# A change to a kernel

A Trainium2 kernel in Tile. Each change is traced through the code before it is run; then its result is given, and at the end why.

## The inputs

From the reference program:

~~~python
D_MODEL = 2048
BATCH = 1
SEQ = 256
DEPTH = 1
CHUNK = 64
GLA_HEADS = 4
GLA_DK = 128
GLA_DV = 256
GLA_QK = GLA_HEADS * GLA_DK
GLA_V = GLA_HEADS * GLA_DV
GLA_LORA = 16
GLA_TAU = 16.0
RWKV_HEADS = 16
RWKV_HD = 64
RWKV_W = RWKV_HEADS * RWKV_HD
DECAY_LORA = 96
AAA_LORA = 96
GATE_LORA = 256
GN_EPS = 64e-5
N_BRANCH = 2
D_FF = 5632
NORM_EPS = 1e-6
GLA_SPLITS = (GLA_QK, GLA_QK, GLA_V, GLA_V, GLA_LORA)
GLA_IN = 2 * GLA_QK + 2 * GLA_V + GLA_LORA
RWKV_SPLITS = (RWKV_W, RWKV_W, RWKV_W, DECAY_LORA, AAA_LORA, GATE_LORA)
RWKV_IN = 3 * RWKV_W + DECAY_LORA + AAA_LORA + GATE_LORA
D_IN = GLA_IN + RWKV_IN + N_BRANCH * D_MODEL
BRANCH_IN = GLA_V + RWKV_W
kernel_name = "hybrid_gla_rwkv7_macaron_block"
_first_inputs = setup_inputs
_narrow_inputs = setup_inputs
~~~

The reference program's inputs, by name, type and shape:

~~~text
x: float32 [1, 256, 2048]
ffn1_norm: float32 [1, 2048]
ffn1_wg: float32 [1, 2048, 5632]
ffn1_wu: float32 [1, 2048, 5632]
ffn1_wd: float32 [1, 5632, 2048]
mix_norm: float32 [1, 2048]
w_in: float32 [1, 2048, 10704]
gla_w_a2: float32 [1, 16, 512]
gla_b_a: float32 [1, 512]
gla_gn_w: float32 [1, 256]
rwkv_mu: float32 [1, 3520]
rwkv_w0: float32 [1, 1024]
rwkv_w_w2: float32 [1, 96, 1024]
rwkv_a0: float32 [1, 1024]
rwkv_w_a2: float32 [1, 96, 1024]
rwkv_w_g2: float32 [1, 256, 1024]
rwkv_k_k: float32 [1, 1024]
rwkv_k_a: float32 [1, 1024]
rwkv_r_k: float32 [1, 16, 64]
rwkv_lnx_w: float32 [1, 1024]
rwkv_lnx_b: float32 [1, 1024]
gate_b: float32 [1, 4096]
w_branch: float32 [1, 2048, 2048]
w_out: float32 [1, 2048, 2048]
ffn2_norm: float32 [1, 2048]
ffn2_wg: float32 [1, 2048, 5632]
ffn2_wu: float32 [1, 2048, 5632]
ffn2_wd: float32 [1, 5632, 2048]
final_norm: float32 [2048]
~~~

## The kernel

This version passes the check below.

~~~python
import math
from contextlib import ExitStack, contextmanager
import numpy as np
import concourse.bacc as bacc
import concourse.bass as bass
import concourse.tile as tile
from concourse import mybir
from concourse._compat import with_exitstack
from concourse.bass_utils import run_bass_kernel_spmd
F32 = mybir.dt.float32
F32R = mybir.dt.float32r
U8 = mybir.dt.uint8
AF = mybir.ActivationFunctionType
ALU = mybir.AluOpType
AX = mybir.AxisListType
P = 128
SEQ = 256
D = 2048
D_FF = 5632
CH = 64
NB = 512
NT = SEQ // P
EPS = 1e-6
GN_EPS = 64e-5
DECAY = math.exp(-0.5)
Q_OFF, K_OFF, V_OFF, R_OFF, A_OFF = 0, 512, 1024, 2048, 3072
RR_OFF, RK_OFF, RV_OFF, LORA_OFF, GATE_OFF = 3088, 4112, 5136, 6160, 6608
C_ID, C_ME, C_MO, C_MI, C_EYE, C_BLK, C_SCAN, C_SEL = 0, 128, 192, 256, 320, 384, 512, 1024
C_MSK = 1026
C_N = C_MSK + 12 * 64
LEVELS = (1, 2, 4, 8, 16, 32)
R_F1, R_MIX, R_F2, R_W0, R_A0, R_KK, R_KA, R_RK = 0, 16, 32, 48, 56, 64, 72, 80
R_MUR, R_MUK, R_BA, R_MUW, R_MUA, R_MUG = 88, 96, 104, 108, 109, 110
R_N = 112
def constants():
    c = np.zeros((P, C_N), np.float32)
    i = np.arange(P)
    s = i % CH
    t = np.arange(CH)
    c[:, C_ID:C_ID + P] = np.eye(P)
    strict = (s[:, None] < t[None, :]).astype(np.float32)
    low = (i < CH)[:, None]
    c[:, C_ME:C_ME + CH] = np.where(low, -strict, strict)
    c[:, C_MO:C_MO + CH] = np.where(low, strict, -strict)
    c[:, C_MI:C_MI + CH] = s[:, None] <= t[None, :]
    c[:, C_EYE:C_EYE + CH] = s[:, None] == t[None, :]
    c[:, C_BLK:C_BLK + P] = (i[:, None] // CH) == (i[None, :] // CH)
    c[:, C_SCAN:C_SCAN + 512] = (np.arange(512) % CH != 0)[None, :]
    c[:, C_SEL:C_SEL + 2] = (i[:, None] // CH) == np.arange(2)[None, :]
    for n, w in enumerate(LEVELS):
        same = (s[:, None] // (2 * w)) == (t[None, :] // (2 * w))
        row = same & ((s[:, None] // w) % 2 == 1) & ((t[None, :] // w) % 2 == 0)
        col = same & ((s[:, None] // w) % 2 == 0) & ((t[None, :] // w) % 2 == 1)
        c[:, C_MSK + 2 * n * CH:C_MSK + (2 * n + 1) * CH] = row
        c[:, C_MSK + (2 * n + 1) * CH:C_MSK + (2 * n + 2) * CH] = col
    return c
@with_exitstack
def block_kernel(ctx, tc, A, out, dbg=None):
    nc = tc.nc
    PSUM, DRAM = bass.MemoryType.PSUM, bass.MemoryType.DRAM
    const = ctx.enter_context(tc.tile_pool(name="const", bufs=1))
    actp = ctx.enter_context(tc.tile_pool(name="actp", bufs=1))
    small = ctx.enter_context(tc.tile_pool(name="small", bufs=4))
    tiny = ctx.enter_context(tc.tile_pool(name="tiny", bufs=4))
    dram = ctx.enter_context(tc.tile_pool(name="dram", bufs=1, space=DRAM))
    pmm = ctx.enter_context(tc.tile_pool(name="pmm", bufs=4, space=PSUM))
    psm = ctx.enter_context(tc.tile_pool(name="psm", bufs=4, space=PSUM))
    cnt = [0]
    def nm(s):
        cnt[0] += 1
        return f"{s}_{cnt[0]}"
    def mk(pool, shape, tag, dtype=F32, bufs=None):
        return pool.tile(shape, dtype, tag=tag, name=nm(tag), bufs=bufs)
    def h2(shape):
        return mk(small, shape, "h2")
    def tn(shape, tag, bufs=2):
        return mk(tiny, shape, tag, bufs=bufs)
    def pst(shape):
        return mk(psm, shape, "ps")
    def tap(name, ap):
        if dbg and name in dbg:
            nc.sync.dma_start(dbg[name], ap)
    @contextmanager
    def phase(name):
        with tc.tile_pool(name=name, bufs=1, reuse_waits="tile") as pool:
            yield pool
    def mm(*args, **kw):
        tc.keep_in_program_order(nc.tensor.matmul(*args, **kw))
    def tr(*args):
        tc.keep_in_program_order(nc.tensor.transpose(*args))
    now, side = [0.0], []
    def later(gen, delay=0.0):
        side.append([now[0] + delay, len(side), gen])
    def step(task):
        wait = next(task[2], None)
        if wait is None:
            side.remove(task)
        else:
            task[0] = max(task[0], now[0] - 3.0) + wait
    def tick(us):
        now[0] += us
        for task in sorted(side, key=lambda a: a[0]):
            if task[0] <= now[0]:
                step(task)
    def drain(until=None):
        while side and not (until and until()):
            step(min(side, key=lambda a: a[0]))
    cst = const.tile([P, C_MSK], F32, name="cst")
    msk = const.tile([P, 2 * len(LEVELS), CH], U8, name="msk")
    vec = const.tile([P, R_N], F32, name="vec")
    nc.sync.dma_start(cst[:, 0:P], A["c_f32"][:, 0:P])
    ident = cst[:, C_ID:C_ID + P]
    eye = cst[:, C_EYE:C_EYE + CH]
    blk = cst[:, C_BLK:C_BLK + P]
    scanm = cst[:, C_SCAN:C_SCAN + 512]
    mu = A["rwkv_mu"][0]
    def vectors():
        rows = h2([P, P])
        nc.gpsimd.memset(rows, 0.0)
        for r0, src in (
            (R_F1, A["ffn1_norm"][0]),
            (R_MIX, A["mix_norm"][0]),
            (R_F2, A["ffn2_norm"][0]),
            (R_W0, A["rwkv_w0"][0]),
            (R_A0, A["rwkv_a0"][0]),
            (R_KK, A["rwkv_k_k"][0]),
            (R_KA, A["rwkv_k_a"][0]),
            (R_RK, A["rwkv_r_k"][0].rearrange("h d -> (h d)")),
            (R_MUR, mu[0:1024]),
            (R_MUK, mu[1024:2048]),
            (R_BA, A["gla_b_a"][0]),
            (R_MUG, mu[3264:3520]),
        ):
            v = src.rearrange("(r c) -> r c", c=P)
            nc.gpsimd.dma_start(rows[r0:r0 + v.shape[0], :], v)
        nc.gpsimd.dma_start(rows[R_MUW:R_MUW + 2, 0:96], mu[3072:3264].rearrange("(r c) -> r c", c=96))
        pv = pst([P, P])
        tr(pv[:, 0:R_N], rows[0:R_N, :], ident[0:R_N, 0:R_N])
        nc.vector.tensor_copy(vec, pv[:, 0:R_N])
    def col(r, n=P):
        return vec[0:n, r:r + 1]
    wpool = {}
    def wload(parts, width):
        raw = mk(wpool["pool"], [P, 4, NB], "raw", bufs=wpool["raw"])
        for src, off, n in parts:
            nc.sync.dma_start(raw[:, :, off:off + n], src.rearrange("(k p) n -> p k n", p=P))
        res = []
        for h in range(2):
            hi = mk(wpool["pool"], [P, 2, NB], "hi", F32R, wpool["split"])
            lo = mk(wpool["pool"], [P, 2, NB], "lo", F32R, wpool["split"])
            src = raw[:, 2 * h:2 * h + 2, 0:width]
            with tc.high_priority():
                nc.scalar.copy(hi[:, :, 0:width], src)
                nc.vector.tensor_sub(lo[:, :, 0:width], src, hi.bitcast(F32)[:, :, 0:width])
            for k in range(2):
                res.append((hi[:, k, 0:width], lo[:, k, 0:width]))
        return res
    def linear(xhl, nk, wsrc, width=NB):
        ps = [mk(pmm, [P, NB], "pm") for _ in range(NT)]
        for kg in range(nk // 4):
            for j, (hi, lo) in enumerate(wload(wsrc(kg * 4 * P), width)):
                kt = 4 * kg + j
                for t in range(NT):
                    xh, xl = xhl(kt, t)
                    o = ps[t][:, 0:width]
                    mm(o, xh, hi, start=kt == 0, stop=False)
                    mm(o, xh, lo, start=False, stop=False)
                    mm(o, xl, hi, start=False, stop=kt == nk - 1)
                tick(6 * width / 2400)
        return ps
    def cols(w, c0, n=NB):
        return lambda r0: [(w[r0:r0 + 4 * P, c0:c0 + n], 0, n)]
    def rsqrt(dst, ss, scale, eps):
        v = tn(list(ss.shape), "rsv")
        h = tn(list(ss.shape), "rsh")
        nc.vector.tensor_scalar(v, ss, scale, eps, ALU.mult, ALU.add)
        nc.gpsimd.memset(h, -0.5)
        nc.gpsimd.tensor_tensor(dst, v, h, ALU.pow)
    def split(hi, lo, src):
        nc.scalar.copy(hi, src)
        nc.vector.tensor_sub(lo, src, hi.bitcast(F32))
    class Normed:
        def __init__(self, x, g0):
            self.x, self.g0, self.done = x, g0, 0
            self.part = tn([P, NT, 4], "part")
            self.rinv = tn([P, NT], "rinv")
            if g0 is not None:
                self.xh = mk(actp, [P, D // P, SEQ], "xh", F32R)
                self.xl = mk(actp, [P, D // P, SEQ], "xl", F32R)
        def stats(self, c):
            for t in range(NT):
                sq = h2([P, NB])
                nc.scalar.activation(sq, self.x[:, t, c * NB:(c + 1) * NB], AF.Square,
                                     accum_out=self.part[:, t, c:c + 1])
            if c == 3:
                ss = tn([P, NT], "ss")
                nc.vector.tensor_reduce(ss, self.part, AX.X, ALU.add)
                rsqrt(self.rinv, ss, 1.0 / D, EPS)
        def block(self, c):
            x, xh, xl = self.x, self.xh, self.xl
            for kt in range(4 * c, 4 * c + 4, 2):
                yield 1.0
                ps = pst([P, 2, SEQ])
                for j in range(2):
                    for t in range(NT):
                        tr(ps[:, j, t * P:(t + 1) * P], x[:, t, (kt + j) * P:(kt + j + 1) * P], ident)
                for j in range(2):
                    g = col(self.g0 + kt + j)
                    nc.scalar.activation(xh[:, kt + j, :], ps[:, j, :], AF.Copy, scale=g)
                    nc.vector.scalar_tensor_tensor(
                        xl[:, kt + j, :], ps[:, j, :], g, xh.bitcast(F32)[:, kt + j, :], ALU.mult, ALU.subtract)
            self.stats(c)
            self.done += 1
        def __call__(self, kt, t):
            drain(lambda: self.done > kt // 4)
            return self.xh[:, kt, t * P:(t + 1) * P], self.xl[:, kt, t * P:(t + 1) * P]
    def transposed(srcs, hi, lo):
        for t in range(NT):
            yield 2.0
            ps = pst([P, 4, P])
            for j in range(4):
                tr(ps[:, j, :], srcs[t][:, j * P:(j + 1) * P], ident)
            split(hi[:, :, t * P:(t + 1) * P], lo[:, :, t * P:(t + 1) * P], ps)
    def of(tiles):
        def get(kt, t):
            drain(lambda: len(tiles) > kt // 4)
            hi, lo = tiles[kt // 4]
            return hi[:, kt % 4, t * P:(t + 1) * P], lo[:, kt % 4, t * P:(t + 1) * P]
        return get
    def ffn(pool, x, xT, wg, wu, wd, then):
        for b0, nb in ((0, 4), (4, 4), (8, 3)):
            hid = []
            def hidden(hs):
                hi, lo = mk(pool, [P, 4, SEQ], "hid", F32R, 12), mk(pool, [P, 4, SEQ], "hid", F32R, 12)
                yield from transposed(hs, hi, lo)
                hid.append((hi, lo))
            for b in range(b0, b0 + nb):
                pg = linear(xT, 16, cols(wg, b * NB))
                pu = linear(xT, 16, cols(wu, b * NB))
                hs = []
                for t in range(NT):
                    s = h2([P, NB])
                    nc.scalar.activation(s, pg[t], AF.Silu, scale=xT.rinv[:, t:t + 1])
                    nc.vector.scalar_tensor_tensor(s, pu[t], xT.rinv[:, t:t + 1], s, ALU.mult, ALU.mult)
                    hs.append(s)
                later(hidden(hs))
            xhl = of(hid)
            for c in range(D // NB):
                pd = linear(xhl, 4 * nb, cols(wd[b0 * NB:(b0 + nb) * NB], c * NB))
                for t in range(NT):
                    xs = x[:, t, c * NB:(c + 1) * NB]
                    nc.vector.scalar_tensor_tensor(xs, pd[t], 0.5, xs, ALU.mult, ALU.add)
                if b0 == 8:
                    then(c)
    xd = dram.tile([P, NT, D], F32, name="xd")
    with phase("f1") as f1:
        wpool.update(pool=f1, raw=4, split=5)
        x = mk(f1, [P, NT, D], "x")
        for h in range(4):
            for t in range(NT):
                hs = slice(h * NB, (h + 1) * NB)
                nc.sync.dma_start(x[:, t, hs], A["x"][0, t * P:(t + 1) * P, hs])
        vectors()
        n1 = Normed(x, R_F1)
        for c in range(4):
            later(n1.block(c))
        n2 = []
        def to_mixer(c):
            if not n2:
                n2.append(Normed(x, R_MIX))
            later(n2[0].block(c), 1.5)
        ffn(f1, x, n1, A["ffn1_wg"][0], A["ffn1_wu"][0], A["ffn1_wd"][0], to_mixer)
        nc.gpsimd.dma_start(cst[:, P:C_MSK], A["c_f32"][:, P:C_MSK])
        mf = mk(f1, [P, 2 * len(LEVELS), CH], "hid", F32, 12)
        nc.gpsimd.dma_start(mf.rearrange("p a b -> p (a b)"), A["c_f32"][:, C_MSK:C_N])
        nc.vector.tensor_copy(msk, mf)
        tap("x1", x)
        nc.gpsimd.dma_start(xd, x)
        xT = n2[0]
        rinv = xT.rinv
        w_in = A["w_in"][0]
        def lora_cols(r0):
            return [(w_in[r0:r0 + 4 * P, A_OFF:A_OFF + 16], 0, 16),
                    (w_in[r0:r0 + 4 * P, LORA_OFF:LORA_OFF + 448], 16, 448)]
        lora_ps = linear(xT, 16, lora_cols, 464)
    mixer = ExitStack()
    mw = mixer.enter_context(phase("mw"))
    wpool.update(pool=mw, raw=3, split=3)
    mg = mixer.enter_context(phase("mg"))
    def ot():
        return mk(mg, [P, 4, SEQ], "ot", F32R, 6)
    def rowscaled(ps, width=NB):
        res = []
        for t in range(NT):
            s = h2([P, NB])
            nc.scalar.activation(s[:, 0:width], ps[t][:, 0:width], AF.Copy, scale=rinv[:, t:t + 1])
            res.append(s)
        return res
    def chan_major(dsts, srcs, scale=1.0):
        for t in range(NT):
            yield 2.0
            ps = pst([P, 4, P])
            for j in range(4):
                tr(ps[:, j, :], srcs[t][:, j * P:(j + 1) * P], ident)
            j = 0
            for d in dsts:
                n = d.shape[1]
                nc.scalar.mul(d[:, :, t * P:(t + 1) * P], ps[:, j:j + n, :], scale)
                j += n
    def shifted(d, p, m, n=P):
        nc.vector.tensor_sub(d[0:n, 1:SEQ], p[0:n, 0:SEQ - 1], p[0:n, 1:SEQ])
        nc.vector.tensor_scalar(d[0:n, 0:1], p[0:n, 0:1], -1.0, None, ALU.mult)
        nc.vector.scalar_tensor_tensor(p[0:n], d[0:n], m, p[0:n], ALU.mult, ALU.add)
    lora = const.tile([P, 4, SEQ], F32, name="lora")
    gla_a = tn([16, SEQ], "gla_a", 1)
    w_lo, a_lo, g_lo = lora[0:96, 0, :], lora[0:96, 1, :], lora[:, 2:4, :]
    def low_rank(tok):
        for t in range(NT):
            yield 2.0
            ps = pst([P, 4, P])
            psa = pst([P, P])
            tr(ps[0:96, 0, :], tok[t][:, 16:112], ident)
            tr(ps[0:96, 1, :], tok[t][:, 112:208], ident)
            tr(ps[:, 2, :], tok[t][:, 208:336], ident)
            tr(ps[:, 3, :], tok[t][:, 336:464], ident)
            tr(psa[0:16, :], tok[t][:, 0:16], ident)
            ts = slice(t * P, (t + 1) * P)
            nc.scalar.copy(lora[0:96, 0:2, ts], ps[0:96, 0:2, :])
            nc.scalar.copy(lora[:, 2:4, ts], ps[:, 2:4, :])
            nc.scalar.copy(gla_a[:, ts], psa[0:16, :])
        for j, (r, n) in enumerate(((R_MUW, 96), (R_MUA, 96), (R_MUG, P), (R_MUG + 1, P))):
            shifted(h2([P, SEQ]), lora[:, j, :], col(r, n), n)
        nc.scalar.activation(w_lo, w_lo, AF.Tanh)
        nc.scalar.activation(g_lo, g_lo, AF.Sigmoid)
        tap("lora", lora)
    later(low_rank(rowscaled(lora_ps, 464)))
    oglaT = []
    gpx = ExitStack()
    gp = gpx.enter_context(phase("gla"))
    def g1(shape, tag, bufs=1):
        return mk(gp, shape, tag, F32, bufs)
    gk, gq, kdec = g1([P, 4, SEQ], "gk"), g1([P, 4, SEQ], "gq"), g1([P, NT, 4, P], "kdec")
    la, mn = g1([P, 4, SEQ], "la"), g1([P, 4, SEQ], "mn")
    et, gss, gri = g1([P, 16], "et"), g1([P, 8], "gss"), g1([P, 8], "gri")
    wa2, gnw = g1([16, 512], "wa2"), g1([P, 256], "gnw")
    nc.gpsimd.dma_start(wa2, A["gla_w_a2"][0])
    nc.gpsimd.dma_start(gnw, A["gla_gn_w"][0].partition_broadcast(P))
    gv, gr, og = [], [], []
    def gla_keys(tok):
        yield from chan_major([gk], tok)
        for hp in range(2):
            yield 1.0
            ps = pst([P, 2, SEQ])
            for j in range(2):
                h = 2 * hp + j
                mm(ps[:, j, :], wa2[:, h * P:(h + 1) * P], gla_a, start=True, stop=True)
                b = col(R_BA + h)
                nc.scalar.activation(la[:, h, :], ps[:, j, :], AF.Abs, bias=b)
                nc.vector.tensor_scalar(mn[:, h, :], ps[:, j, :], b, 0.0, ALU.add, ALU.min)
        nc.scalar.activation(la, la, AF.Exp, scale=-1.0)
        nc.vector.tensor_scalar(la, la, 1.0, None, ALU.add)
        nc.scalar.activation(la, la, AF.Ln)
        nc.vector.tensor_sub(mn, mn, la)
        for hp in range(2):
            hs = slice(2 * hp, 2 * hp + 2)
            nc.vector.tensor_tensor_scan(la[:, hs, :].rearrange("p h t -> p (h t)"), scanm,
                                         mn[:, hs, :].rearrange("p h t -> p (h t)"), 0.0, ALU.mult, ALU.add)
        cum4 = la.rearrange("p h (c s) -> p (h c) s", s=CH)
        nc.scalar.activation(et, cum4[:, :, CH - 1], AF.Exp, scale=1.0 / 16)
        mn4 = mn.rearrange("p h (c s) -> p (h c) s", s=CH)
        nc.vector.tensor_sub(mn4, cum4[:, :, CH - 1:CH].to_broadcast([P, 16, CH]), cum4)
        nc.scalar.activation(mn, mn, AF.Exp, scale=1.0 / 16)
        nc.vector.tensor_mul(gk, gk, mn)
        yield 18.0
        for t in range(NT):
            ps = pst([P, 4, P])
            for h in range(4):
                tr(ps[:, h, :], gk[:, h, t * P:(t + 1) * P], ident)
            nc.scalar.copy(kdec[:, t], ps)
            yield 1.0
    def gla_out():
        og.extend(g1([P, NT, NB], "og", 2) for _ in range(2))
        state = None
        for c in range(4):
            t, r0 = c // 2, (c % 2) * CH
            new = g1([P, 4, 256], "gst", 2)
            for hp in range(2):
                yield 1.0
                ps = pst([P, 2, 256])
                for j in range(2):
                    h = 2 * hp + j
                    mm(ps[:, j, :], kdec[r0:r0 + CH, t, h, :], gv[hp][r0:r0 + CH, t, j * 256:(j + 1) * 256],
                       start=True, stop=True)
                if state is None:
                    nc.scalar.copy(new[:, 2 * hp:2 * hp + 2, :], ps)
                else:
                    for j in range(2):
                        h = 2 * hp + j
                        nc.vector.scalar_tensor_tensor(new[:, h, :], state[:, h, :], et[:, 4 * h + c:4 * h + c + 1],
                                                       ps[:, j, :], ALU.mult, ALU.add)
            state = new
            yield 1.0
            for hp in range(2):
                yield 1.0
                ps = pst([P, 2, 256])
                for j in range(2):
                    h = 2 * hp + j
                    mm(ps[r0:r0 + CH, j, :], gq[:, h, c * CH:(c + 1) * CH], state[:, h, :], start=True, stop=True)
                nc.vector.tensor_copy(og[hp][r0:r0 + CH, t, :].rearrange("p (j v) -> p j v", j=2), ps[r0:r0 + CH])
        tap("gla_o0", og[0])
        each = [(hp, t, j, 4 * hp + 2 * t + j, slice(j * 256, (j + 1) * 256))
                for hp in range(2) for t in range(NT) for j in range(2)]
        for hp, t, j, i, cs in each:
            nc.scalar.activation(h2([P, 256]), og[hp][:, t, cs], AF.Square, accum_out=gss[:, i:i + 1])
        rsqrt(gri, gss, 1.0 / 256, EPS)
        for hp, t, j, i, cs in each:
            nc.vector.scalar_tensor_tensor(og[hp][:, t, cs], og[hp][:, t, cs], gri[:, i:i + 1], gnw, ALU.mult, ALU.mult)
    def gla_gated():
        for hp in range(2):
            nc.vector.tensor_mul(og[hp], og[hp], gr[hp])
            hi, lo = ot(), ot()
            yield from transposed([og[hp][:, t, :] for t in range(NT)], hi, lo)
            oglaT.append((hi, lo))
        tap("gla_T0", oglaT[0][0].bitcast(F32))
    later(gla_keys(rowscaled(linear(xT, 16, cols(w_in, K_OFF)))))
    later(chan_major([gq], rowscaled(linear(xT, 16, cols(w_in, Q_OFF))), 128 ** -0.5))
    for res, off, func in ((gv, V_OFF, AF.Copy), (gr, R_OFF, AF.Silu)):
        for i in range(2):
            ps = linear(xT, 16, cols(w_in, off + i * NB))
            v = g1([P, NT, NB], "gvr", 4)
            for t in range(NT):
                nc.scalar.activation(v[:, t, :], ps[t], func, scale=rinv[:, t:t + 1])
            res.append(v)
        if res is gv:
            later(gla_out(), 2.0)
    drain()
    for _ in gla_gated():
        pass
    E, O = slice(0, CH), slice(CH, P)
    ROWS = (E, O)
    orwT = []
    def c4(a):
        return a.rearrange("p (c s) -> p c s", s=CH)
    def bc(a, n=4):
        return a.unsqueeze(1).to_broadcast([a.shape[0], n, a.shape[1]])
    def rt(shape, tag, bufs=2, dtype=F32):
        return mk(rw, shape, tag, dtype, bufs)
    half = []
    def rwkv_in(hh):
        rk = [rt([P, 2, SEQ], "rkr", 6) for _ in range(2)]
        later(chan_major(rk, rowscaled(linear(xT, 16, cols(w_in, RK_OFF + hh * NB)))))
        rr = [rt([P, 2, SEQ], "rkr", 6) for _ in range(2)]
        later(chan_major(rr, rowscaled(linear(xT, 16, cols(w_in, RR_OFF + hh * NB)))))
        ps = linear(xT, 16, cols(w_in, RV_OFF + hh * NB))
        rv, vp = rt([P, NT, NB], "rv"), [rt([P, NB], "vp", 2) for _ in range(NT)]
        for t in range(NT):
            nc.scalar.activation(rv[:, t, :], ps[t], AF.Copy, scale=rinv[:, t:t + 1])
        nc.vector.memset(vp[0][0:1, :], 0.0)
        for t in range(NT):
            nc.gpsimd.dma_start(vp[t][1:P, :], rv[0:P - 1, t, :])
        nc.gpsimd.dma_start(vp[1][0:1, :], rv[P - 1:P, 0, :])
        muv = rt([P, NB], "muv", 1)
        nc.gpsimd.dma_start(muv, mu[2048 + hh * NB:2048 + (hh + 1) * NB].partition_broadcast(P))
        for t in range(NT):
            nc.vector.tensor_sub(vp[t], vp[t], rv[:, t, :])
            nc.vector.tensor_mul(vp[t], vp[t], muv)
        for t in range(NT):
            nc.vector.tensor_add(rv[:, t, :], rv[:, t, :], vp[t])
        tap(f"rv{hh}", rv)
        half.append((rk, rr, rv, ot(), ot()))
    def lane(first):
        for p in range(first, 8, 2):
            while len(half) <= p // 4:
                yield 1.0
            rk, rr, rv, hi, lo = half[p // 4]
            pl = p % 4
            yield from pair(p // 4, pl, rk[pl // 2][:, pl % 2, :], rr[pl // 2][:, pl % 2, :], rv, hi, lo)
            finished.append(p)
            if all(i in finished for i in range(4 * (p // 4), 4 * (p // 4) + 4)):
                orwT.append((hi, lo))
    finished = []
    W = 1.9
    def pair(hh, pl, rk, rr, rv, hi, lo):
        p = 4 * hh + pl
        ch = slice(p * P, (p + 1) * P)
        ww, wa, wg2 = rt([96, P], "ww"), rt([96, P], "wa"), rt([P, 2, P], "wg2")
        nc.gpsimd.dma_start(ww, A["rwkv_w_w2"][0][:, ch])
        nc.gpsimd.dma_start(wa, A["rwkv_w_a2"][0][:, ch])
        nc.gpsimd.dma_start(wg2, A["rwkv_w_g2"][0][:, ch].rearrange("(k p) n -> p k n", p=P))
        lns = []
        for name in ("rwkv_lnx_w", "rwkv_lnx_b"):
            ln = rt([P, CH], name)
            v = A[name][0][ch].rearrange("(e d) -> e d", d=CH)
            for e in range(2):
                nc.gpsimd.dma_start(ln[ROWS[1 - e]], v[e, :].partition_broadcast(CH))
            lns.append(ln)
        def et_(tag):
            return rt([P, SEQ], tag, 1)
        shifted(rt([P, SEQ], "sh", 1), rk, col(R_MUK + p))
        shifted(rt([P, SEQ], "sh", 1), rr, col(R_MUR + p))
        kk, rn = et_("kk"), et_("rn")
        nc.vector.tensor_scalar(kk, rk, col(R_KK + p), None, ALU.mult)
        nc.scalar.activation(rn, kk, AF.Square)
        yield 2 * W
        ps = pst([P, 2, SEQ])
        mm(ps[:, 0, :], ww, w_lo, start=True, stop=True)
        mm(ps[:, 1, :], wa, a_lo, start=True, stop=True)
        psn = pst([P, SEQ])
        mm(psn, blk, rn, start=True, stop=True)
        pt, at, pi = et_("pt"), et_("at"), et_("pi")
        nc.scalar.activation(pt, ps[:, 0, :], AF.Sigmoid, bias=col(R_W0 + p))
        nc.scalar.activation(at, ps[:, 1, :], AF.Sigmoid, bias=col(R_A0 + p))
        nc.vector.tensor_scalar(rn, psn, 1e-24, None, ALU.max)
        nc.scalar.activation(rn, rn, AF.Sqrt)
        nc.vector.tensor_tensor_scan(pi, scanm[:, 0:SEQ], pt, 0.0, ALU.mult, ALU.add)
        nc.vector.reciprocal(rn, rn)
        nc.scalar.activation(pt, pi, AF.Exp, scale=-DECAY)
        nc.scalar.activation(pi, pi, AF.Exp, scale=DECAY)
        pc = rt([P, 4], "pc")
        nc.vector.tensor_copy(pc, c4(pt)[:, :, CH - 1])
        nc.vector.tensor_mul(kk, kk, rn)
        nc.vector.tensor_scalar(rn, at, -1.0, col(R_KA + p), ALU.add, ALU.mult)
        nc.vector.scalar_tensor_tensor(rk, rn, 1.0, rk, ALU.add, ALU.mult)
        nc.vector.tensor_mul(at, at, kk)
        nc.vector.scalar_tensor_tensor(rn, rr, col(R_RK + p), rk, ALU.mult, ALU.mult)
        tap(f"kk{p}", kk)
        tap(f"km{p}", rk)
        tap(f"pt{p}", pt)
        kr = rt([P, 4, 2, CH], "kr")
        bk = rt([P, 4, 2, CH], "bk")
        for e, r in enumerate(ROWS):
            nc.vector.tensor_mul(kr[r, :, 1 - e, :], c4(rr)[r], c4(pt)[r])
            nc.vector.tensor_mul(kr[r, :, e, 1:CH], c4(kk)[r, :, 1:CH], c4(pt)[r, :, 0:CH - 1])
            nc.vector.tensor_copy(kr[r, :, e, 0:1], c4(kk)[r, :, 0:1])
            nc.vector.tensor_mul(bk[r, :, e, :], c4(at)[r], c4(pi)[r])
            nc.vector.tensor_mul(bk[r, :, 1 - e, :], c4(rk)[r], c4(pi)[r])
        uv = rt([P, 2, 4, CH], "uv")
        for e in range(2):
            for par in range(2):
                src = rv[par * CH:(par + 1) * CH, :, pl * P + e * CH:pl * P + (e + 1) * CH]
                nc.gpsimd.dma_start(uv[ROWS[1 - e], e, :, :].rearrange("s (t r) d -> s t r d", r=2)[:, :, par, :], src)
        yield 10.0
        def quads(ps, lhs, rhs):
            for c in range(4):
                for e, r in enumerate(ROWS):
                    mm(ps[r, c, :], lhs(e, r, c), rhs(e, r, c), start=True, stop=True)
        def own(a):
            return lambda e, r, c: a[r, c, :]
        ak = rt([P, 2, 4, CH], "ak")
        lt = rt([P, 2, 4, P], "lt")
        for e, r in enumerate(ROWS):
            ps = pst([P, 4, P])
            for c in range(4):
                mm(ps[:, c, :], bk[r, c].rearrange("p a s -> p (a s)"),
                                 kr[r, c].rearrange("p a s -> p (a s)"), start=True, stop=True)
            m = (C_ME, C_MO)[e]
            ck, cr = e * CH, (1 - e) * CH
            nc.vector.tensor_mul(ak[:, e], ps[:, :, ck:ck + CH], bc(cst[:, m:m + CH]))
            nc.vector.tensor_mul(lt[:, e, :, cr:cr + CH], ps[:, :, cr:cr + CH], bc(cst[:, C_MI:C_MI + CH]))
        yield W / 2
        for e, r in enumerate(ROWS):
            ps = pst([P, 4, CH])
            for c in range(4):
                tr(ps[:, c, :], bk[r, c].rearrange("p a s -> p (a s)"), ident[r, r])
            nc.scalar.copy(lt[:, e, :, e * CH:(e + 1) * CH], ps)
        psb = pst([P, 4])
        for c in range(4):
            cs = slice(c * CH, (c + 1) * CH)
            for e, r in enumerate(ROWS):
                mm(psb[ROWS[1 - e], c:c + 1], rn[r, cs], cst[r, C_SEL + e:C_SEL + e + 1], start=True, stop=True)
        bon = rt([P, 4], "bon")
        nc.vector.tensor_copy(bon, psb)
        tap(f"bon{p}", bon)
        yield W
        wp = rt([P, 4, CH], "wp")
        ps = pst([P, 4, CH])
        quads(ps, lambda e, r, c: kr[r, c, e, :], lambda e, r, c: ident[r, r])
        nc.scalar.copy(wp, ps)
        ps = pst([P, 4, CH])
        quads(ps, lambda e, r, c: ak[ROWS[1 - e], e, c, :], lambda e, r, c: uv[ROWS[1 - e], e, c, :])
        for e, r in enumerate(ROWS):
            nc.scalar.mul(uv[r, e], ps[r], -1.0)
        xx, xt = rt([P, 4, CH], "xx"), rt([P, 4, CH], "xt")
        def lvl(n, tr, r=slice(0, P)):
            return bc(msk[r, 2 * n + tr, :])
        def nt(e, r, c):
            return ak[r, e, c, :]
        flat = "p c s -> p (c s)"
        nc.vector.tensor_copy(xt, bc(eye))
        for e, r in enumerate(ROWS):
            nc.vector.copy_predicated(xt[r], lvl(0, 1, r), ak[r, e])
        nc.vector.transpose(xx.rearrange(flat), xt.rearrange(flat))
        for n in range(1, len(LEVELS)):
            ps = pst([P, 4, CH])
            quads(ps, nt, own(xx))
            y1 = rt([P, 4, CH], "y1")
            nc.scalar.copy(y1, ps)
            yield W
            ps = pst([P, 4, CH])
            quads(ps, own(xt), own(y1))
            nc.vector.copy_predicated(xx, lvl(n, 0), ps)
            if n < len(LEVELS) - 1:
                nc.vector.transpose(xt.rearrange(flat), xx.rearrange(flat))
            yield W
        ps = pst([P, 4, P])
        quads(ps, own(xx), lambda e, r, c: lt[r, e, c, :])
        for e, r in enumerate(ROWS):
            nc.scalar.copy(lt[r, e], ps[r])
        yield W
        ps = pst([P, 4, P])
        quads(ps, own(wp), lambda e, r, c: lt[r, e, c, :])
        for e, r in enumerate(ROWS):
            nc.vector.tensor_sub(kr[r, :, e, :], bc(eye[r, :]), ps[r, :, e * CH:(e + 1) * CH])
            nc.vector.tensor_sub(kr[r, :, 1 - e, :], kr[r, :, 1 - e, :], ps[r, :, (1 - e) * CH:(2 - e) * CH])
        yl = rt([P, 4, CH], "yl")
        st = None
        for c in range(4):
            yield W
            psf = [pst([P, CH]) for _ in range(2)]
            for e, r in enumerate(ROWS):
                mm(psf[e], lt[:, e, c, :], uv[:, e, c, :], start=True, stop=c == 0)
                if c:
                    mm(psf[e], kr[r, c].rearrange("p a s -> p (a s)"), st[r, :], start=False, stop=True)
            if c < 3:
                new = rt([P, CH], "st")
                for e, r in enumerate(ROWS):
                    nc.vector.tensor_scalar(new[r], psf[e][r], pc[r, c:c + 1], None, ALU.mult)
                st = new
            for e in range(2):
                o = ROWS[1 - e]
                nc.scalar.copy(yl[o, c, :], psf[e][o])
        tap(f"y{p}", yl)
        s1, s2, rs = rt([P, 4], "s1"), rt([P, 4], "s2"), rt([P, 4], "rs")
        sq = rt([P, 4, CH], "sq", 1)
        nc.vector.tensor_reduce(s1, yl, AX.X, ALU.add)
        nc.vector.tensor_scalar(s1, s1, 1.0 / CH, None, ALU.mult)
        nc.vector.tensor_sub(yl, yl, s1.unsqueeze(2).to_broadcast([P, 4, CH]))
        nc.scalar.activation(sq, yl, AF.Square)
        nc.vector.tensor_reduce(s2, sq, AX.X, ALU.add)
        rsqrt(rs, s2, 1.0 / CH, GN_EPS)
        nc.vector.tensor_mul(yl, yl, rs.unsqueeze(2).to_broadcast([P, 4, CH]))
        nc.vector.tensor_mul(yl, yl, bc(lns[0]))
        nc.vector.tensor_add(yl, yl, bc(lns[1]))
        for e in range(2):
            o = ROWS[1 - e]
            nc.vector.tensor_mul(sq[o], uv[o, e], bon[o].unsqueeze(2).to_broadcast([CH, 4, CH]))
        nc.vector.tensor_add(yl, yl, sq)
        yield 6.0
        ps = pst([P, 2, SEQ])
        for k in range(2):
            mm(ps[:, 0, :], wg2[:, k, :], g_lo[:, k, :], start=k == 0, stop=k == 1)
        gt = rt([P, SEQ], "gt")
        nc.scalar.copy(gt, ps[:, 0, :])
        for c in range(4):
            for e, r in enumerate(ROWS):
                o = ROWS[1 - e]
                mm(ps[r, 1, c * CH:(c + 1) * CH], yl[o, c, :], ident[o, o], start=True, stop=True)
        nc.vector.tensor_mul(gt, gt, ps[:, 1, :])
        split(hi[:, pl, :], lo[:, pl, :], gt)
        tap(f"orw{p}", gt)
    gpx.close()
    rwx = ExitStack()
    rw = rwx.enter_context(phase("rw"))
    rwkv_in(0)
    later(lane(0))
    later(lane(1), 30.0)
    rwkv_in(1)
    wb = A["w_branch"][0]
    gb = A["gate_b"][0]
    md = dram.tile([4, P, NT, NB], F32, name="md")
    def gate(c0):
        ps = linear(xT, 16, cols(w_in, GATE_OFF + c0))
        b = mk(mg, [P, NB], "gb", F32, 1)
        nc.sync.dma_start(b, gb[c0:c0 + NB].partition_broadcast(P))
        s = mk(mg, [P, NT, NB], "mg", F32, 2)
        for t in range(NT):
            nc.vector.scalar_tensor_tensor(s[:, t, :], ps[t], rinv[:, t:t + 1], b, ALU.mult, ALU.add)
        nc.scalar.activation(s, s, AF.Sigmoid)
        return s
    xg, xr = of(oglaT), of(orwT)
    for j in range(4):
        s = gate(j * NB)
        ps = linear(xg, 8, cols(wb, j * NB))
        for t in range(NT):
            nc.vector.tensor_mul(s[:, t, :], s[:, t, :], ps[t])
        nc.gpsimd.dma_start(md[j], s)
    sig2 = [gate(D + j * NB) for j in range(2)]
    drain()
    rwx.close()
    mt = mixer.enter_context(phase("mt"))
    merged = []
    def merge(j):
        ps = linear(xr, 8, cols(wb[1024:2048], j * NB))
        s, m = sig2[j], mk(mt, [P, NT, NB], "mr", F32, 2)
        nc.gpsimd.dma_start(m, md[j])
        for t in range(NT):
            nc.vector.tensor_mul(s[:, t, :], s[:, t, :], ps[t])
        nc.vector.tensor_add(s, s, m)
        def split_up():
            hi, lo = mk(mt, [P, 4, SEQ], "mt", F32R, 8), mk(mt, [P, 4, SEQ], "mt", F32R, 8)
            yield from transposed([s[:, t, :] for t in range(NT)], hi, lo)
            merged.append((hi, lo))
        later(split_up(), 1.5)
    for j in range(4):
        merge(j)
        if j < 2:
            sig2.append(gate(D + (2 + j) * NB))
    xp = ctx.enter_context(tc.tile_pool(name="xp", bufs=1, side="right", reuse_waits="tile"))
    x = mk(xp, [P, NT, D], "x2")
    nc.gpsimd.dma_start(x, xd)
    xm = of(merged)
    n3 = None
    for c in range(D // NB):
        ps = linear(xm, 16, cols(A["w_out"][0], c * NB))
        for t in range(NT):
            xs = x[:, t, c * NB:(c + 1) * NB]
            nc.vector.tensor_add(xs, xs, ps[t])
        n3 = n3 or Normed(x, R_F2)
        later(n3.block(c), 1.5)
    tap("x2", x)
    mixer.close()
    with phase("f2") as f2:
        wpool.update(pool=f2, raw=4, split=5)
        n4 = Normed(x, None)
        fn = mk(f2, [P, D], "fn")
        nc.gpsimd.dma_start(fn, A["final_norm"].partition_broadcast(P))
        def final(c):
            n4.stats(c)
            for t in range(NT):
                xs = x[:, t, c * NB:(c + 1) * NB]
                nc.vector.tensor_mul(xs, xs, fn[:, c * NB:(c + 1) * NB])
        ffn(f2, x, n3, A["ffn2_wg"][0], A["ffn2_wu"][0], A["ffn2_wd"][0], final)
        for t in range(NT):
            for c in range(2):
                cs = slice(c * 1024, (c + 1) * 1024)
                r = n4.rinv[:, t:t + 1]
                if c:
                    nc.scalar.activation(x[:, t, cs], x[:, t, cs], AF.Copy, scale=r)
                else:
                    nc.vector.tensor_scalar(x[:, t, cs], x[:, t, cs], r, None, ALU.mult)
                nc.sync.dma_start(out[0, t * P:(t + 1) * P, cs], x[:, t, cs])
def kernel(**inputs):
    nc = bacc.Bacc("TRN2", target_bir_lowering=False, num_devices=1)
    arrays, args = {}, {}
    given = dict(inputs, c_f32=constants())
    for name, a in given.items():
        a = np.ascontiguousarray(a)
        arrays[f"in_{name}_dram"] = a
        args[name] = nc.dram_tensor(f"in_{name}_dram", a.shape, mybir.dt.from_np(a.dtype), kind="ExternalInput").ap()
    out = nc.dram_tensor("out_0_dram", (1, SEQ, D), F32, kind="ExternalOutput").ap()
    with tile.TileContext(nc, schedule_with_timeline_sim=True) as tc:
        block_kernel(tc, args, out)
    r = run_bass_kernel_spmd(nc, [arrays], core_ids=[0])
    return r.results[0]["out_0_dram"]
~~~

## The check

Each version is built for the chip and then run in the instruction-level simulator with its race detector on. The run must end, and the outputs must be finite and agree with the reference within bounds. A version can fail by a data race, a semaphore race, a deadlock, NaN or inf, wrong values, a read of memory that it has not written, or a refusal by the build. The simulator fills memory that was never written with NaN and refuses most reads of bytes that still belong to an earlier tile. Tile gives a tile its slot at its first write; tiles of one tag take their slots in the order in which the code first writes them, while other ready work may be reordered; a deadlock over slots is found when the kernel is built. The race detector takes semaphore waits and drains, with what follows from them, as order. Queue order serves between TensorE's matmuls and transposes, except in the row-tile case below; on another engine it does not order a compute instruction's write after an earlier compute instruction's read, whatever the distance. It also counts as data races, when nothing orders them, two engines on one PSUM bank and 32-partition quadrant, reads included; two matmuls from different row tiles of one tiling mode into one bank and quadrant; and two Pool instructions in which different Q7 cores both read or both write the same 16 partitions, the cores being counted from each operand's start partition. A wait on an engine's compute instruction covers its earlier compute instructions. Most reads of SBUF or PSUM bytes last written under another tensor's name are refused, padding included.

## Change 1, to the kernel above

~~~diff
--- before.py
+++ after.py
@@ -114,11 +114,16 @@
     blk = cst[:, C_BLK:C_BLK + P]
     scanm = cst[:, C_SCAN:C_SCAN + 512]
     mu = A["rwkv_mu"][0]
-    def vectors():
-        rows = h2([P, P])
+    vec1 = const.tile([P, 16], F32, name="vec1")
+    row1 = const.tile([16, P], F32, name="row1")
+    nc.scalar.dma_start(row1, A["ffn1_norm"][0].rearrange("(r c) -> r c", c=P))
+    def first_vector():
+        pv = pst([P, 16])
+        tr(pv, row1, ident[0:16, 0:16])
+        nc.vector.tensor_copy(vec1, pv)
+    def vectors(rows):
         nc.gpsimd.memset(rows, 0.0)
         for r0, src in (
-            (R_F1, A["ffn1_norm"][0]),
             (R_MIX, A["mix_norm"][0]),
             (R_F2, A["ffn2_norm"][0]),
             (R_W0, A["rwkv_w0"][0]),
@@ -134,16 +139,21 @@
             v = src.rearrange("(r c) -> r c", c=P)
             nc.gpsimd.dma_start(rows[r0:r0 + v.shape[0], :], v)
         nc.gpsimd.dma_start(rows[R_MUW:R_MUW + 2, 0:96], mu[3072:3264].rearrange("(r c) -> r c", c=96))
+        yield 60.0
         pv = pst([P, P])
         tr(pv[:, 0:R_N], rows[0:R_N, :], ident[0:R_N, 0:R_N])
         nc.vector.tensor_copy(vec, pv[:, 0:R_N])
     def col(r, n=P):
+        if r < R_MIX:
+            return vec1[0:n, r:r + 1]
         return vec[0:n, r:r + 1]
-    wpool = {}
+    wpool, loads = {}, []
     def wload(parts, width):
         raw = mk(wpool["pool"], [P, 4, NB], "raw", bufs=wpool["raw"])
         for src, off, n in parts:
             nc.sync.dma_start(raw[:, :, off:off + n], src.rearrange("(k p) n -> p k n", p=P))
+        if loads:
+            loads.pop(0)()
         res = []
         for h in range(2):
             hi = mk(wpool["pool"], [P, 2, NB], "hi", F32R, wpool["split"])
@@ -256,11 +266,14 @@
     with phase("f1") as f1:
         wpool.update(pool=f1, raw=4, split=5)
         x = mk(f1, [P, NT, D], "x")
-        for h in range(4):
+        def xload(c):
+            cs = slice(c * NB, (c + 1) * NB)
             for t in range(NT):
-                hs = slice(h * NB, (h + 1) * NB)
-                nc.sync.dma_start(x[:, t, hs], A["x"][0, t * P:(t + 1) * P, hs])
-        vectors()
+                nc.sync.dma_start(x[:, t, cs], A["x"][0, t * P:(t + 1) * P, cs])
+        xload(0)
+        loads.extend(lambda c=c: xload(c) for c in range(1, 4))
+        first_vector()
+        later(vectors(mk(tiny, [P, P], "rows", bufs=1)))
         n1 = Normed(x, R_F1)
         for c in range(4):
             later(n1.block(c))
@@ -354,6 +367,8 @@
             for j in range(2):
                 h = 2 * hp + j
                 mm(ps[:, j, :], wa2[:, h * P:(h + 1) * P], gla_a, start=True, stop=True)
+            for j in range(2):
+                h = 2 * hp + j
                 b = col(R_BA + h)
                 nc.scalar.activation(la[:, h, :], ps[:, j, :], AF.Abs, bias=b)
                 nc.vector.tensor_scalar(mn[:, h, :], ps[:, j, :], b, 0.0, ALU.add, ALU.min)
~~~

### Trace

1. The hunks, in order.
- Hunk 1: adds `vec1` [128,16] and `row1` [16,128] in `const`, a DMA on the ACT queue into `row1`, and `first_vector` (transpose into a `ps` tile [128,16], copy to `vec1`). `vectors` takes `rows` as an argument and drops the `R_F1` row load.
- Hunk 2: `yield 60.0` makes `vectors` a generator. `col` returns `vec1` for r < 16. `wload` pops one deferred load after its weight DMAs.
- Hunk 3: only `xload(0)` is traced at once; blocks 1 to 3 of `x` go into `loads`. `rows` moves from tag `h2` to `tiny`, tag `rows`, bufs 1. `vectors` joins `side` ahead of the four `n1.block` tasks.
- Hunk 4: in `gla_keys` both matmuls into `ps` now come before the ScalarE and VectorE reads.

2. Hunk 1, operands. `ffn1_norm` has 2048 values, so the view is [16,128], float32 on both sides: a plain copy with no cast, legal from the ACT queue per the Trainium skill, "DMA: Bandwidth & Descriptors". `tr(pv, row1, ident[0:16, 0:16])` takes 16 partitions in and gives [128,16] in PSUM, 64 bytes per partition. `ident` is written by `nc.sync.dma_start(cst[:, 0:P], ...)`, traced earlier. `vec1` is written whole before any block is stepped. `n1` reads `col(0..15)`, all below `R_MIX` = 16, so all from `vec1`. Rows 0 to 15 of `rows` are covered by `memset(rows, 0.0)`, so the later transpose of `rows[0:112]` reads written bytes only. Growth is 64 + 512 + 512 bytes before padding; small.

3. Does each `x` block get traced as written before it is traced as read? Dependencies follow trace order, so the generators are run by hand. `side` starts as V (`vectors`), B0, B1, B2, B3, all at time 0. A step sets `task[0] = max(task[0], now[0] - 3.0) + wait`.
First `linear`, kg=0: `wload` issues the weights and pops `xload(1)`. Traced so far: blocks 0 and 1. Then `xhl(0, 0)` calls `drain(lambda: self.done > kt // 4)`, that is done > 0, with now = 0. `min` takes the first of equal times.
- V: memset and DMAs, yields 60, time 60.
- B0, B1, B2, B3 in turn: each runs only to its first `yield 1.0`, no instruction; each time becomes 1.
- B0 (time 1, first): transposes kt=0,1, yields, time 2.
- B1 (time 1): transposes kt=4,5, columns 512:768, block 1, loaded. Time 2.
- B2 (time 1, below B0's 2): `tr(ps[:, j, t * P:(t + 1) * P], x[:, t, (kt + j) * P:(kt + j + 1) * P], ident)` with kt=8: columns 1024:1280, block 2.
At this point done is still 0, so the drain has not ended, and only one `wload` has run. Is `xload(2)` traced? It is popped in the `wload` of kg=1, after all four kt of kg=0. It is not traced yet.

4. The rest of that drain. B3 (time 1) transposes kt=12,13, columns 1536:1792, block 3, whose load is popped only at kg=2. Then B0 (time 2) does kt=2,3, `stats(0)`, done = 1, and the drain ends. So eight transposes read `x[:, t, 1024:1280]` and `x[:, t, 1536:1792]` ahead of any write of those bytes in trace order.

5. What becomes of those reads. Tile sees a read followed by a write, so `xload(2)` and `xload(3)` are made to wait for the transposes; the read comes before the write on every schedule, with a semaphore between them, which makes it no race. `x` has its slot from `xload(0)`. `f1` is the first phase, and nothing else wrote that slot, so the bytes are unwritten, NaN in the simulator. The first such access is `tr` of `x[:, 0, 1024:1152]`. From there the contents go to `xh[:, 8:10]`, `xl[:, 8:10]`, then `xh[:, 12:14]`, and into every gate and up matmul of the first FFN at kt=8, 9, 12, 13. Those slices of `xh` are never recomputed for `n1`. The passing code traced all eight `x` DMAs before `later(n1.block(c))`, and that order is what was removed.

6. Could a cycle stop the build first? `xload(2)` on the SP queue waits on B2's transposes. These need `ident`, `x`'s slot and a `ps` slot. The `ps` slots (4) are taken in order by `first_vector`, B0, B1, B2, B3; B3 needs the slot of `first_vector`, freed by the copy to `vec1`, which needs only `row1` and `ident`. All these transposes precede the first `mm` in TensorE program order and depend only on DMAs issued before `xload(2)`. No cycle forms.

7. The second halves. After kt=0 of kg=0, `tick(6 * 512 / 2400)` brings now to 1.28; B1 to B3 stand at 2, not due. B0 stands at 2 as well, since its last step returned None and removed it. After kt=1, now = 2.56: B1, B2, B3 step. B2 transposes kt=10,11 and runs `stats(2)` over columns 1024:1536; B3 does kt=14,15, `stats(3)` and the `rsqrt` into `rinv`. All of this is still inside kg=0, before `xload(2)`. So blocks 2 and 3 are read whole before loading, and `part[:, t, 2:4]` and `rinv` take the unwritten contents too.

8. The delayed `vec`. V is due at 60. Each `linear` of 16 kt adds 20.48, so `tick` steps V near the end of the third `linear`, where it transposes `rows` and writes `vec`. The drains for `n1` end before reaching V, as all blocks finish by now = 2.56. The first reader of `vec` is `n2[0].block` with `col(R_MIX + ...)`, scheduled only when `b0 == 8`, hundreds of ticks later. `rows` now has its own tag with bufs 1, so it holds no `h2` slot while `stats` rotates through them. The extra `ps` tile is written and copied out in one step. This place closes on the `tick` at now ≥ 60.

9. Hunk 4. `ps` is [128,2,256] float32, 2048 bytes, one bank. Both matmuls use `start=True, stop=True` on disjoint columns. The second start clears written-bits, not data, by the Trainium skill, "PSUM — Partial Sum Buffer", and nothing accumulates, so half 0 keeps its values. The two matmuls share rows 0:16, one row tile, so queue order serves. The ScalarE and VectorE reads share the bank, and Tile serializes same-bank pairs of two engines within one tile. `h` is recomputed in the second loop: hp=1 gives h=2,3 and `col(106)`, `col(107)` from `vec`. Values are unchanged.

10. Weighing. Steps 2, 6, 8 and 9 close. Steps 3, 4 and 7 give a fault that is certain on every schedule: `x` columns 1024:2048 are read before `xload(2)` and `xload(3)`, because the drain interleaves all four blocks while only one deferred load has been popped. The first event is the transpose of `x[:, 0, 1024:1152]`, a read of memory not yet written; the NaN in `xh`, `rinv` and the output follows from it. If the read itself passes unreported, the failure would surface as NaN instead. The forecast is a failure at the unwritten read.

Verdict before the run: it reads memory that it has not written, or goes out of bounds (chance of passing: 2 in 100).

### Result

The version was refused by the build.

~~~text
ValueError: Not enough space for pool "rw" with 74.8125 kb per partition, max_allocated=0 in MemoryType.SB. There was 74.25 kb per partition left
  Pool allocated at kernel.py:85
  line 767, in kernel: block_kernel(tc, args, out)
~~~

## Trying a fix

The message says pool "rw" wants 74.8125 kb per partition and 74.25 kb is left: 0.5625 kb, or 576 bytes, short. The change leaves `rw` alone but enlarges two pools that stay open beneath it: `vec1` (64 bytes) and `row1` (512) in `const`, and `rows` (512) in `tiny`, 1088 bytes in all. Without them 512 bytes would be spare, so step 2's "small" growth is what overflows. Both staging tiles serve only the first FFN, so they belong in `f1`, which closes before `rw` opens; only `vec1` must last beyond its copy. The refusal also hides the fault of steps 3, 4 and 7: blocks 2 and 3 are queued before `xload(2)` and `xload(3)` are traced. A repair can queue each block together with its load, which keeps the loads deferred.

~~~diff
--- before.py
+++ after.py
@@ -116,7 +116,7 @@
     mu = A["rwkv_mu"][0]
     vec1 = const.tile([P, 16], F32, name="vec1")
-    row1 = const.tile([16, P], F32, name="row1")
-    nc.scalar.dma_start(row1, A["ffn1_norm"][0].rearrange("(r c) -> r c", c=P))
     def first_vector():
+        row1 = mk(f1, [16, P], "row1")
+        nc.scalar.dma_start(row1, A["ffn1_norm"][0].rearrange("(r c) -> r c", c=P))
         pv = pst([P, 16])
         tr(pv, row1, ident[0:16, 0:16])
@@ -267,15 +267,14 @@
         wpool.update(pool=f1, raw=4, split=5)
         x = mk(f1, [P, NT, D], "x")
+        n1 = Normed(x, R_F1)
         def xload(c):
             cs = slice(c * NB, (c + 1) * NB)
             for t in range(NT):
                 nc.sync.dma_start(x[:, t, cs], A["x"][0, t * P:(t + 1) * P, cs])
+            later(n1.block(c))
         xload(0)
         loads.extend(lambda c=c: xload(c) for c in range(1, 4))
         first_vector()
-        later(vectors(mk(tiny, [P, P], "rows", bufs=1)))
-        n1 = Normed(x, R_F1)
-        for c in range(4):
-            later(n1.block(c))
+        later(vectors(mk(f1, [P, P], "rows")))
         n2 = []
         def to_mixer(c):
~~~

Moving 1024 bytes out from under `rw` more than covers the 576 missing; 448 bytes stay spare. `f1` grows to about 137 kb, below the room that `mw`, `mg` and `rw` share later. Each block is now queued after its own load, and finishes in order, before its kt: block 2 during kg=1, block 3 during kg=2, so `rinv` gets four written parts. Remaining risk is an unseen limit or scheduling order in later phases; it looks small. Chance of passing: 89 in 100.

The patched version passed the check.

The pass confirms that the space fits and that the two mends together suffice; no run tested either alone, and the patched version was not run on a chip. The patch cures the fault for the check, adds no excess order and keeps `loads`. It gives up only tracing the `row1` DMA ahead of `x`'s and queueing all blocks at once. An `h2` slot for `row1` might serve too, untested. The words "Both staging tiles serve only the first FFN" are too wide for `rows`: its values reach later phases through `vec`, but `rows` itself is last read while `f1` is open, which is why it can live there.

## Why change 1 failed

`const` and `tiny` are entered on `ctx`, so their tiles stay reserved while `rw` is open, and the pools open together must fit the roughly 208 KiB that the Trainium skill, "SBUF — State Buffer", gives as usable. Before the change `rows` borrowed an `h2` slot and cost nothing.

The second fault has its own rule: dependencies follow trace order, so a read traced before its write gets the old bytes on every schedule.

On a chip. The build refuses this version, so no program exists and nothing reaches a chip.

The trace in hindsight. Step 2 closed space with "Growth is 64 + 512 + 512 bytes before padding; small." The count was right, but the margin was assumed. No step listed the pools open at `rw = rwx.enter_context(phase("rw"))`, though every shape and `bufs` is printed. With each tile rounded up to 32 bytes, `const` 10,016, `actp` 32,768, `small` 8,192, `tiny` 1,856, `mw` 49,152, `mg` 34,816 and `rw` 76,608 sum to 213,408, above 208 KiB (212,992). That is 416 bytes over, while the message reports 576: the build's own limit here is 212,832, so a sum just below 208 KiB could still be refused.

Step 8 noted that `rows` "now has its own tag with bufs 1" only as a gain, missing that `tiny` lives to the end. Step 7's "B0 stands at 2 as well" is false: B0 had been removed from `side`. Step 10's "Steps 2, 6, 8 and 9 close" is false for step 2, and its "first event", the transpose of `x[:, 0, 1024:1152]`, was never reached: the refusal over space came first.

The early read of blocks 2 and 3 follows from the code, but no run showed it, since the build refusal came first. The patched version does not have it: `later(n1.block(c))` inside `xload` queues a block only after its load is traced.

To carry over. When a change adds a tile or a new tag to a pool that is still open in a fuller phase, add up in bytes all pools open at the fullest phase before calling the growth small; here 1,088 bytes met a 512-byte margin.
